# A change to a kernel

A Trainium2 kernel in Tile. Each change is traced through the code before it is run; then its result is given, and at the end why.

## The inputs

From the reference program:

~~~python
D_MODEL = 1024
BATCH = 1
SEQ = 512
DEPTH = 2
N_A = DEPTH // 2
N_B = DEPTH - N_A
POOL_WINDOWS = (2, 4, 8, 16)
N_POOL_GROUPS = len(POOL_WINDOWS)
GROUP_CH = D_MODEL // N_POOL_GROUPS
HEAD_DIM = 64
N_Q_HEADS = D_MODEL // HEAD_DIM
N_KV_HEADS = 4
Q_PER_KV = N_Q_HEADS // N_KV_HEADS
WINDOW = 128
BLOCK = 128
ROPE_THETA = 10000.0
ATTN_SCALE = 1.0 / math.sqrt(HEAD_DIM)
NEG_INF = -1e30
D_FF = 2816
CONV_WIDTH = 3
RMS_EPS = 1e-6
N_MIXERS = 2
N_A_LAYERS = (DEPTH + 1) // 2
N_B_LAYERS = DEPTH // 2
NORM_EPS = 1e-5
D_FF_2 = 4 * D_MODEL
N_MOD = 6
S5_WIDTH = D_MODEL
S5_GROUP = 16
S5_GROUPS = S5_WIDTH // S5_GROUP
S5_STATE = 64
S5_CHUNK = 128
S5_DT_MIN = 0.001
S5_DT_MAX = 0.1
M2_D_INNER = 2 * D_MODEL
M2_HEADDIM = 64
M2_HEADS = M2_D_INNER // M2_HEADDIM
M2_GROUPS = 4
M2_HPG = M2_HEADS // M2_GROUPS
M2_STATE = 128
M2_CONV = 4
M2_CHUNK = 128
M2_CONV_DIM = M2_D_INNER + 2 * M2_GROUPS * M2_STATE
M2_IN_DIM = M2_D_INNER + M2_CONV_DIM + M2_HEADS
M2_DT_MIN = 0.001
def setup_inputs(seed=0):
    out = dict(first_inputs(seed))
    for name, value in second_inputs(seed + 1).items():
        if name != "x":
            out[name + "_2"] = value
    return out
def setup_inputs(seed=0):
    import zlib
    import numpy as np
    out = dict(_drawn_inputs(seed))
    spreads = {}
    factors = {'ffn_conv_b': 3.481,
     'norm_mix_g_2': 5.718,
     'norm_mlp_g_2': 3.869,
     's5_lambda_re_2': 64.0,
     's5_lambda_im_2': 64.0,
     's5_log_dt_2': 64.0,
     's5_b_re_2': 64.0,
     's5_b_im_2': 64.0,
     's5_c_re_2': 64.0,
     's5_c_im_2': 64.0,
     's5_b_glu_2': 8.0,
     'm2_conv_b_2': 43.194,
     'm2_d_2': 52.16,
     'm2_norm_g_2': 25.917}
    for name, (base, spread) in spreads.items():
        noise = np.random.default_rng([zlib.crc32(name.encode()), seed]).standard_normal(out[name].shape)
        drawn = base * np.exp(spread * noise) if base else spread * noise
        out[name] = jnp.asarray(drawn.astype(out[name].dtype))
    for name, factor in factors.items():
        out[name] = (out[name] * factor).astype(out[name].dtype)
    return out
~~~

## The kernel

This version passes the check below. Parts that the changes do not touch are left out, as marked.

~~~python
import math
from contextlib import ExitStack, contextmanager
import numpy as np
import concourse.bass as bass
import concourse.tile as tile
from concourse import mybir
from concourse._compat import with_exitstack
from concourse.masks import make_identity
F32 = mybir.dt.float32
F32R = mybir.dt.float32r
BF16 = mybir.dt.bfloat16
I32 = mybir.dt.int32
# ... lines 13 to 17 left out
P = 128
S = 512
WC = 1024
D = 1024
KD = D // P
# ... lines 23 to 50 left out
def net_kernel(ctx: ExitStack, tc: tile.TileContext, I: dict, out: bass.AP, parts=ALL):
    nc = tc.nc
    V, A, G, T = nc.vector, nc.scalar, nc.gpsimd, nc.tensor
    cst = ctx.enter_context(tc.tile_pool(name="cst", bufs=1))
    xp = ctx.enter_context(tc.tile_pool(name="xp", bufs=1))
    wp = ctx.enter_context(tc.tile_pool(name="wp", bufs=4))
# ... lines 57 to 65 left out
    def at(s="a", dt=F32):
        return ap.tile([P, S], dt, tag="a", name=nm(s))
# ... lines 68 to 71 left out
    def psmm():
        return psm.tile([P, 512], F32, tag="mm", name=nm("mm"))
    FULL = (0, S)
# ... lines 75 to 98 left out
    def load_vecs(tiles):
# ... lines 100 to 115 left out
        def turn():
            for t0, t1, rt in rows:
                pt = psmm()
# ... lines 119 to 130 left out
    def load_x():
        with tc.tile_pool(name="xld", bufs=4) as xld:
# ... lines 133 to 138 left out
            for k in range(KD):
                pt = psmm()
# ... lines 141 to 143 left out
    def wchunk(src, perm=False, gain=None, small=False, later=None):
        _, a, b = src.shape
        n = a * b
        st = wp.tile([P, WC], F32, tag="ws", bufs=3, name=nm("ws"))
        if small:
            hi, lo = at("wh", F32R), at("wl", F32R)
        else:
            hi = wp.tile([P, WC], F32R, tag="wh", name=nm("wh"))
# ... lines 152 to 161 left out
        if perm:
# ... lines 163 to 169 left out
    def chunks(W, k0, nk, c0, ncol=256, kmax=4, gain=None, **kw):
        for k in range(0, nk, kmax):
            n = min(kmax, nk - k)
            r = (k0 + k) * P
            yield wchunk(W[r:r + n * P, c0:c0 + ncol].rearrange("(k p) n -> p k n", p=P),
                         gain=gain and (gain[0], gain[1] + k), **kw) + (k, n)
    def mm3(ps, wh, wl, xh, xl, first, last):
        T.matmul(ps, wh, xh, start=first, stop=False)
        T.matmul(ps, wh, xl, start=False, stop=False)
        return T.matmul(ps, wl, xh, start=False, stop=last).ins
    def mm_chunk(ps, ch, q, xh, xl, nk, span):
        wh, wl, k0, n = ch
        qs, ts = slice(q * P, (q + 1) * P), slice(*span)
        for k in range(n):
            ins = mm3(ps, wh[:, k, qs], wl[:, k, qs], xh[k0 + k][:, ts], xl[k0 + k][:, ts],
                      k0 + k == 0, k0 + k == nk - 1)
        return ins
    def project(W, k0, nk, c0, tiles, xh, xl, evac, **kw):
        for n in range(tiles[0], tiles[1], 2):
            ps = [psmm(), psmm()]
            for ch in chunks(W, k0, nk, c0 + n * P, **kw):
                for q in range(2):
                    mm_chunk(ps[q], ch, q, xh, xl, nk, FULL)
            for q in range(2):
                evac(n + q, ps[q], FULL)
    class Held:
        def __init__(self, runs):
            self.runs, self.ch, self.ap = runs, {}, {}
# ... lines 198 to 200 left out
        def load_apart(self, i):
            W, k0, nk, c0, apart, kw = self.runs[i]
            m = nk - apart
            self.ap[i] = [(wh, wl, k + m, n) for wh, wl, k, n in chunks(
                W, k0 + m, apart, c0, **{**kw, "kmax": 512 // kw.get("ncol", 256)}, small=True)]
        def load_run(self, i):
            W, k0, nk, c0, apart, kw = self.runs[i]
            self.ch[i] = list(chunks(W, k0, nk - apart, c0, **kw))
            if i not in self.ap:
                self.load_apart(i)
            self.ch[i] += self.ap[i]
        def run(self, hf, xh, xl, evac):
            for i, (W, k0, nk, c0, apart, kw) in enumerate(self.runs):
                if i not in self.ch:
                    self.load_run(i)
                ps, nq = psmm(), kw.get("ncol", 256) // P
                for q in range(nq):
                    for ch in self.ch[i]:
                        mm_chunk(ps[:, 256 * q:256 * q + 256], ch, q, xh, xl, nk, HALVES[hf])
                for q in range(nq):
                    evac(i, q, ps[:, 256 * q:256 * q + 256], HALVES[hf])
    class Norm:
# ... lines 223 to 225 left out
        def add(self, tile_, span):
# ... lines 227 to 230 left out
            if a not in self.seen:
                self.seen.add(a)
                if span == FULL:
# ... lines 234 to 271 left out
        line = Line()
# ... lines 273 to 278 left out
    def split(src, new):
        hi, lo = new("hi", F32R), new("lo", F32R)
        split_to(hi, lo, src, FULL)
# ... lines 282 to 286 left out
    def behind(instructions):
        with ExitStack() as stack:
            for ins in instructions:
                stack.enter_context(tc.issue_after(ins))
            yield
# ... lines 292 to 377 left out
    def vecmat(pool, W, ncb, col, done, perm=False, queue=nc.gpsimd):
# ... lines 379 to 388 left out
        for cb in range(ncb):
            acc = None
            for k in range(KD):
# ... lines 392 to 398 left out
                if k % 2:
                    yield
# ... lines 401 to 405 left out
            if perm:
# ... lines 407 to 413 left out
        yield
        total(*due)
    def ada_units(pool, i):
        if not cond_set:
# ... lines 418 to 421 left out
            yield
# ... lines 423 to 426 left out
        yield from vecmat(pool, I["ada_w_2"][i], 12, lambda k: cond[:, k:k + 1], done,
                          queue=nc.sync if i else nc.gpsimd)
        if i == 0 and s5_on:
            yield from vecmat(pool, I["s5_w_in_2"][0], 2, lambda k: md(0, 0, k),
                              lambda cb, sums: V.tensor_copy(s5c[:, 4 * cb:4 * cb + 4], sums), perm=True)
    def s5_tables(pool, dr):
# ... lines 433 to 435 left out
        far, near = ([at("s5ph").rearrange("p (g t) -> p g t", t=8) for _ in range(2)] for _ in range(2))
        yield from s5_powers(pool, dr, pr, pi, cr, ci, sg, far, near)
        yield
        vr, vi = (at("s5v").rearrange("p (t g) -> p t g", t=8) for _ in range(2))
# ... lines 440 to 443 left out
        next(mats)
        for n in range(8):
            yield from s5_phasors(dr, n, far, near)
            for _ in range(5):
                next(mats)
                yield
        yield from mats
    def s5_powers(pool, dr, pr, pi, cr, ci, sg, far, near):
# ... lines 452 to 466 left out
        def scr():
            t, o = tt("scr"), iter((0, 64, 128))
            return lambda d: t[:, (lambda i: slice(i, i + 64))(next(o))].bitcast(d)
        exp_exact(dt, scr())
        yield
        G.memset(sg[:64], -1.0)
        G.memset(sg[64:], 1.0)
# ... lines 474 to 479 left out
        yield
# ... lines 481 to 488 left out
        G.memset(pr[:, 0], 1.0)
        G.memset(pi[:, 0], 0.0)
# ... lines 491 to 514 left out
        yield
        for w in (1, 2, 4):
# ... lines 517 to 520 left out
            if w > 1:
                yield
# ... lines 523 to 525 left out
        yield
# ... lines 527 to 531 left out
        def squared(z):
            o, t = next(free), tt("cm")[:, :64]
# ... lines 534 to 540 left out
        yield
        for tab in (near, far):
            G.memset(tab[0][:, :, 0:1], 1.0)
            G.memset(tab[1][:, :, 0:1], 0.0)
            for w in (1, 2, 4):
# ... lines 546 to 551 left out
                yield
    def s5_phasors(dr, n, far, near):
# ... lines 554 to 557 left out
        for i, (a, b, c, d, op) in enumerate(((fr, nr_, fi, ni_, ALU.subtract), (fr, ni_, fi, nr_, ALU.add))):
# ... lines 559 to 563 left out
            yield
    def s5_mats(pool, dr, pr, pi, vr, vi, cr, ci, sg):
# ... lines 566 to 575 left out
        def load(gb):
            g8 = slice(8 * gb, 8 * gb + 8)
            bs = pool.tile([P, 2, 8, 16], F32, tag="bs", bufs=1, name=nm("bs"))
            for e, (u, v) in enumerate(((bre, bim), (bim, bre))):
# ... lines 580 to 582 left out
            for e, (u, v) in enumerate(((cre, cim), (cim, cre))):
# ... lines 584 to 587 left out
        yield
        for gb in range(8):
# ... lines 590 to 611 left out
            yield
            for hf in range(2):
# ... lines 614 to 624 left out
                yield
                vp, t = wide(at("vp")), wide(tt("ct"))
# ... lines 627 to 630 left out
                yield
                if len(pend) > 1:
                    s5_store(pool, dr, *pend.pop(0))
        while pend:
            s5_store(pool, dr, *pend.pop(0))
            yield
    def s5_store(pool, dr, gb, hf, cp, vp, b0, dg):
# ... lines 638 to 644 left out
        pv, pk = bgps[0](), bgps[0]()
# ... lines 646 to 653 left out
        G.tensor_tensor(dd, ident[:16, :16].unsqueeze(1).broadcast_to([16, 4, 16]),
# ... lines 655 to 657 left out
    def s5_toeplitz(pool, dr):
        for n in range(8):
# ... lines 660 to 664 left out
            yield
# ... lines 666 to 668 left out
            yield
# ... lines 670 to 690 left out
    bgps = [psmm]
    def pool_layer(fp):
        ft, sq, dh, dl, ch, xt, xr, band = [], Norm(), [], [], [], [], [], []
# ... lines 694 to 696 left out
        def start():
            A.activation(rs[:, 0:1], eps1, AF.Sqrt)
            src = I["x"].rearrange("b (t p) d -> (b t) p d", p=P)
            for t in range(4):
                a = [at("xld") for _ in range(2)]
# ... lines 702 to 707 left out
            for gi in range(4):
# ... lines 709 to 712 left out
                keep = lambda a, d, base: line(G.affine_select(
                    a, a, pattern=[[d, P]], compare_op=ALU.is_ge, fill=0.0, base=base, channel_multiplier=-d))
                line(G.memset(B, 1.0 / w))
# ... lines 716 to 718 left out
                for t in range(w - 1):
                    line(G.memset(fst[:, t:t + 1], 1.0 / (t + 1)))
# ... lines 721 to 723 left out
            for n in range(0, KD, 4):
                ch.append(wchunk(wv[:, n:n + 4, :], later=S_.setdefault("split", [])))
        def banded(hf):
# ... lines 727 to 739 left out
            for t in (2 * hf, 2 * hf + 1):
                if hf == 0:
                    stats(t)
                a = at("xr"), at("xr")
# ... lines 744 to 752 left out
            for k in range(KD):
                B = band[k // 2]
                kq = slice((k % 4) * P, (k % 4) * P + P)
                ps = psmm()
# ... lines 757 to 763 left out
                if hf == 0:
                    dh.append(at("dh", F32R))
                    dl.append(at("dl", F32R))
# ... lines 767 to 778 left out
        def tail_(hf, nxt):
# ... lines 780 to 782 left out
            for n in range(0, KD, 2):
                ps = psmm()
                wh, wl = ch[n // 4]
                for q in range(2):
# ... lines 787 to 791 left out
                    if hf == 0:
                        ft.append(tt("f") if n + q < 4 else at("f"))
# ... lines 794 to 803 left out
    def ffn_layer(l, phases, late=None, rate=3):
        win, wout = I["ffn_w_in"][l], I["ffn_w_out"][l]
        S_ = {"ah": [], "al": [], "ft": [], "sq": Norm()}
        hd = Held([(win, 0, KD, c, 0, {}) for c in (0, F1)])
# ... lines 808 to 818 left out
        def glu(j, ug, uv):
# ... lines 820 to 824 left out
            hi, lo = at("hi", F32R), at("lo", F32R)
            S_["split"], _ = split_to(hi, lo, tv, FULL)
# ... lines 827 to 838 left out
        def down(n, ps, span, first, last):
            ts = slice(*span)
            ft = S_["ft"]
            if first:
                ft.append(at("f"))
# ... lines 844 to 848 left out
        def body_():
            hh, hl = S_["pre"].hi, S_["pre"].lo
            bg[0](2)
            for ph, (j0, j1) in enumerate(phases):
# ... lines 853 to 855 left out
                for j in range(j0 if ph else 2, j1, 2):
                    pp = {(i, q): psmm() for i in range(2) for q in range(2)}
                    src = [chunks(win, 0, KD, i * F1 + j * P) for i in range(2)]
                    if final and j == j1 - 2:
                        chs = [list(c) for c in src]
                        for q in range(2):
                            for i in range(2):
                                for ch in chs[i]:
                                    mm_chunk(pp[i, q], ch, q, hh, hl, KD, FULL)
                        for i in range(len(tl.runs)):
                            tl.load_apart(i)
                    else:
                        for _ in range(2):
                            for i in range(2):
                                ch = next(src[i])
                                for q in range(2):
                                    mm_chunk(pp[i, q], ch, q, hh, hl, KD, FULL)
# ... lines 873 to 887 left out
    def rope_tables():
        fr = tt("fr")[:1, :P]
        for i in range(32):
            G.memset(fr.rearrange("o (r i) -> o r i", r=4)[:, :, i:i + 1], float(ROPE_FREQ[i]))
        sgn = cst.tile([P, 1], F32, name="sgn")
        for r in range(4):
            G.memset(sgn[32 * r:32 * r + 32], 1.0 if r % 2 else -1.0)
# ... lines 895 to 900 left out
        cos, sin = at("cos"), at("sin")
# ... lines 902 to 911 left out
    def attention_layer(cp, pa, C):
# ... lines 913 to 915 left out
        def load():
            mask = cp.tile([P, 256], F32, name="mask")
            G.memset(mask, 0.0)
            G.affine_select(mask, mask, pattern=[[-1, 256]], compare_op=ALU.is_ge, fill=-1e30, base=P,
                            channel_multiplier=1)
            G.affine_select(mask, mask, pattern=[[1, 256]], compare_op=ALU.is_gt, fill=-1e30, base=0,
# ... lines 922 to 926 left out
            G.tensor_copy(by(snk, "p (g e j) -> p g e j"), by(s0, "p (g j e) -> p g e j"))
            G.tensor_scalar(nsk, snk, -1.0, None, ALU.mult)
            kz = [at("kz") for g in range(4)]
            C.update(mask=mask, snk=snk, nsk=nsk, kz=kz)
            C["kvw"] = [list(chunks(I["w_kv"], 0, KD, c0, gain=("kv_norm_g", 0))) for c0 in (0, 256)]
# ... lines 932 to 939 left out
        def keys_values(hf):
            v = lambda a: a.rearrange("p (j t) -> p j t", j=2)
            half = lambda a: a[:, slice(*HALVES[hf])].unsqueeze(1).broadcast_to([P, 2, 256])
            pk, pv = psmm(), psmm()
            for ps, chs in zip((pk, pv), C["kvw"]):
                for q in range(2):
                    for ch in chs:
                        mm_chunk(ps[:, 256 * q:256 * q + 256], ch, q, S_["pre"].hi, S_["pre"].lo, KD, HALVES[hf])
# ... lines 948 to 957 left out
        def turn_values(hf):
            vf = C["vf", hf]
            for j in range(2):
                pt = psmm()
                for n in range(2):
                    T.transpose(pt[:, n * P:(n + 1) * P], vf[:, 256 * n + j * P:256 * n + (j + 1) * P], ident)
                v2 = at("v2")[:, :256]
                V.tensor_copy(v2, pt[:, :256])
                C.setdefault("v2", []).append(v2)
        def q_proj(g):
            ps = [psmm(), psmm()]
            chs = list(chunks(I["w_q"][0], 0, KD, g * 256, gain=("mix_pre_g", 8)))
            for q in range(2):
                for ch in chs:
                    if q or ch is not chs[0]:
                        yield
                    S_["mm"] = mm_chunk(ps[q], ch, q, S_["pre"].hi, S_["pre"].lo, KD, FULL)
# ... lines 975 to 977 left out
        def o_proj(th):
# ... lines 979 to 981 left out
            for n in range(0, KD, 2):
                ps = psmm()
                chs = list(chunks(wo, 0, KD, n * P))
                for q in range(2):
                    o = ps[:, 256 * q:256 * q + 256]
                    if n + q:
                        yield
                    for ch in chs:
                        mm_chunk(o, ch, q, hi, lo, KD, (0, 256))
                    if th == 0:
                        ft.append(at("f"))
# ... lines 993 to 1000 left out
        def body_():
            st = {}
            def scores(g, n):
# ... lines 1004 to 1025 left out
                G.tensor_tensor(s[:, :, k0:], s[:, :, k0:], rd.unsqueeze(2).broadcast_to([P, 4, nk]), ALU.mult)
                st[g, n] = s
            def turn(g, n):
                s, pts = st[g, n], []
                for hf in range(0 if n else 1, 2):
                    pt = psmm().rearrange("p (r q) -> p r q", r=4)
# ... lines 1032 to 1040 left out
            def values(g, n):
                pts = st.pop((g, n))
                th = n // 2
                if n % 2 == 0:
                    ob[g, th] = at("oh", F32R), at("ol", F32R)
                po = (psn.tile([P, 512], F32, tag="n", name=nm("po")) if n % 2 else
                      pa.tile([P, 512], F32, tag="po", name=nm("po")))
                for i, (hf, pT) in enumerate(pts):
# ... lines 1049 to 1061 left out
            def filler():
                for it in list(work_):
                    if it[1] <= done:
                        if next(it[0], order) is order:
# ... lines 1066 to 1090 left out
    def mlp_layer(i):
# ... lines 1092 to 1096 left out
            r = tt("r")
            A.activation(r, ps, AF.Relu)
            squared(r)
        def squared(r):
            G.tensor_tensor(r, r, r, ALU.mult)
            hi, lo = split(r, at)
            S_["ah"].append(hi)
            S_["al"].append(lo)
            bg[0](1)
        def head(hf, pre):
            S_["pre"] = pre
            rs = S_.setdefault("r", {})
            def evac(i, q, ps, span):
                if hf == 0:
                    rs[i, q] = tt("r")
                A.activation(rs[i, q][:, slice(*span)], ps, AF.Relu)
                if hf:
                    squared(rs.pop((i, q)))
            hd.run(hf, pre.hi, pre.lo, evac)
        def down(n, ps, span, nxt=None):
            ts = slice(*span)
            V.scalar_tensor_tensor(xT[n][:, ts], ps, md(i, 5, n), xT[n][:, ts], ALU.mult, ALU.add)
            if nxt is not None:
                nxt.add(xT[n], span)
            bg[0](1)
        def body_():
            for q in range(4):
                if q:
                    S_["ah"], S_["al"] = [], []
                project(w1, 0, KD, q * 1024, (0 if q else 2 * MLP_HEAD, 8), S_["pre"].hi, S_["pre"].lo, up)
                if q < 3:
                    project(w2, q * KD, KD, 0, (0, 8), S_["ah"], S_["al"], down)
        def tail_(hf, nxt):
            ev = lambda n, ps, span: down(n, ps, span, nxt)
            if hf == 0:
                project(w2, 3 * KD, KD, 0, (0, 2), S_["ah"], S_["al"], ev)
            tl.run(hf, S_["ah"], S_["al"], lambda i, q, ps, span: ev(2 + 2 * i + q, ps, span))
        return Layer(lambda nxt: PreNorm(nxt, eps2, (i, 3, "norm_mlp_g_2")), hd.load, head, body_, tail_,
                     lambda span, nxt, pre: None)
    def s5_layer(dr, pool, pa):
        S_ = {"gh": [None] * KD, "gl": [None] * KD}
        win, wg = I["s5_w_in_2"][0], I["s5_w_glu_2"][0]
        hd = Held([(win, 0, KD, 256 * n, KD if n == 2 else 0, {"perm": True}) for n in range(S5_HEAD)])
        g3 = lambda a: a.rearrange("p (g c) -> p g c", g=8)
        U, vt, ct, rot, xs = {}, {}, {}, {}, {}
        def tabs(n):
            if n < KD:
                vt[n] = [at("vt") for _ in range(2)]
                for i in range(2):
                    nc.gpsimd.dma_start(vt[n][i], dr["tab"][n][:, 1024 + 512 * i:1536 + 512 * i])
                rot[n] = [at("rot") for _ in range(2)]
                for i in range(2):
                    nc.sync.dma_start(rot[n][i], dr["tab"][n][:, 512 * i:512 * i + 512])
        def ctabs(n):
            if n < KD:
                ct[n] = pool.tile([P, 2, 8, P], F32, tag="ct", bufs=2, name=nm("ct"))
                nc.gpsimd.dma_start(ct[n].rearrange("p i g j -> p (i g j)"), dr["tab"][n][:, 2048:])
        def u_out(n, ps, span=FULL):
            if span[0] == 0:
                U[n] = tt("usc")
            usc = U[n]
            cs = slice(span[0] // 8, span[1] // 8)
            t = tt("us")[:, :span[1] - span[0]]
            V.tensor_tensor(t, ps, S_["pre"].rs[:, slice(*span)], ALU.mult)
            a = A.activation(usc.rearrange("p (s c) -> p s c", s=8)[:, :, cs], t.rearrange("p (c s) -> p s c", s=8),
                             AF.Identity, bias=s5c[:, n:n + 1])
            S_["lastu"] = [a.ins]
            if span[1] < S:
                return
            nc.scalar.dma_start(dr["u"][n].rearrange("s (h g c) -> (h g) s c", h=16, g=8),
                                usc.rearrange("p (s c) -> p s c", s=8))
            U[n] = at("U")
            nc.sync.dma_start(U[n], dr["u"][n].rearrange("s (h j) -> (s h) j", h=16))
        def swapped(src):
            sw = tt("sw")
            A.activation(sw[:64], src[64:], AF.Copy)
            A.activation(sw[64:], src[:64], AF.Copy)
            return sw
        def states(n):
            cs, sn = rot.pop(n)
# ... lines 1177 to 1182 stand in the diff
                S_["states"] = T.matmul(pv[:, g * 64:g * 64 + w], vt[n][g // 4][:, (g % 4) * P:(g % 4) * P + P],
                                        U[n][:, g * 64:g * 64 + w], start=True, stop=True).ins
            vt.pop(n)
            sw, t1 = swapped(pv), tt("t1")
            V.tensor_tensor(t1, pv, cs, ALU.mult)
            V.tensor_tensor(sw, sw, sn, ALU.mult)
            V.tensor_tensor(t1, t1, sw, ALU.subtract)
            st = tt("st")
            V.tensor_tensor_scan(st, dec, t1, 0.0, ALU.mult, ALU.add)
# ... lines 1192 to 1199 stand in the diff
            py = pa.tile([P, 512], F32, tag="py", bufs=1, name=nm("py"))
            for g in range(8):
                w = min(P, 512 - g * 64)
                o = py[:, g * 64:g * 64 + w]
                T.matmul(o, ct[n][:, 1, g], U[n][:, g * 64:g * 64 + w], start=True, stop=False)
                S_["last"] = T.matmul(o, ct[n][:, 0, g], xs[n][:, g * 64:g * 64 + w], start=False, stop=True).ins
            ct.pop(n), U.pop(n), xs.pop(n)
            ys = tt("ys")
            A.activation(ys, py, AF.Copy)
            nc.scalar.dma_start(dr["y"][n].rearrange("g (j c) -> j g c", c=64), g3(ys))
        def gelu(n):
            yf = tt("yf")
            nc.sync.dma_start(yf, dr["y"][n].rearrange("g (h j) -> (g h) j", h=16))
            A.activation(yf, yf, AF.Gelu_apprx_tanh)
            nat = yf.rearrange("p (s c) -> p c s", s=8)
            hi, lo = at("gh", F32R), at("gl", F32R)
            c3 = lambda a: a.rearrange("p (c s) -> p c s", s=8)
            A.activation(c3(hi), nat, AF.Copy)
            G.tensor_tensor(c3(lo), nat, f(c3(hi)), ALU.subtract)
            S_["gh"][n], S_["gl"][n] = hi, lo
        def load():
            hd.load()
            tabs(0)
            ctabs(0)
            tabs(1)
        def head(hf, pre):
            S_["pre"] = pre
            hd.run(hf, pre.hi, pre.lo, lambda i, q, ps, span: u_out(2 * i + q, ps, span))
        def glu_mm(pp, chs, ks):
            for i in range(2):
                for ch in chs[i]:
                    wh, wl, k0, n = ch
                    for q in range(2):
                        for k in range(n):
                            if k0 + k in ks:
                                qs = slice(q * P, (q + 1) * P)
                                mm3(pp[2 * i + q], wh[:, k, qs], wl[:, k, qs], S_["gh"][k0 + k], S_["gl"][k0 + k],
                                    k0 + k == 0, k0 + k == KD - 1)
        def glu(n, pv, pg, span, nxt=None):
            ts = slice(*span)
            sgm = tt("sgm")[:, ts]
            A.activation(sgm, pg, AF.Sigmoid, bias=vc("s5_b_glu_2", KD + n))
            V.scalar_tensor_tensor(sgm, pv, vc("s5_b_glu_2", n), sgm, ALU.add, ALU.mult)
            V.scalar_tensor_tensor(xT[n][:, ts], sgm, md(0, 2, n), xT[n][:, ts], ALU.mult, ALU.add)
            if S_["nxt"] is not None:
                S_["nxt"].add(xT[n], span)
        def body_():
            hh, hl = S_["pre"].hi, S_["pre"].lo
            tabs(2)
            tabs(3)
            def project_u(j):
                ps = [psmm(), psmm()]
                for ch in chunks(win, 0, KD, j * P, perm=True):
                    for q in range(2):
# ... lines 1254 to 1267 stand in the diff
                if n == 0:
                    stack = ExitStack()
                    for ins in S_["lastu"]:
                        stack.enter_context(tc.issue_after(ins))
                if n < KD:
                    states(n)
                    tabs(n + 4)
                    ctabs(n + 1)
                if n == 0:
                    stack.close()
                if 0 <= n - 1 < KD:
                    outputs(n - 1)
                if 0 <= n - 2 < KD:
                    gelu(n - 2)
                if n >= 5:
                    with tc.issue_after(S_["last"]):
                        glu_mm(pp, c0, range(gk, n - 4))
                    gk = n - 4
            S_["gk"] = gk
            S_["pp"], S_["c0"] = pp, c0
        def tail_(hf, nxt):
            S_["nxt"] = nxt
            gh, gl = S_["gh"], S_["gl"]
            if hf == 0:
                glu_mm(S_["pp"], S_["c0"], range(S_["gk"], KD))
                for q in range(2):
                    glu(q, S_["pp"][q], S_["pp"][2 + q], FULL)
                for n in (2, 4):
                    pp = [psmm() for _ in range(4)]
                    cv, cg = chunks(wg, 0, KD, n * P), chunks(wg, 0, KD, D + n * P)
                    for _ in range(2):
                        for i, src in enumerate((cv, cg)):
                            ch = next(src)
                            for q in range(2):
                                mm_chunk(pp[2 * i + q], ch, q, gh, gl, KD, FULL)
                    for q in range(2):
                        glu(n + q, pp[q], pp[2 + q], FULL)
            if hf == 0:
                S_["wg"] = [list(chunks(wg, 0, KD, i * D + 6 * P)) for i in range(2)]
            pp = [psmm(), psmm()]
            for i in range(2):
                for q in range(2):
                    for ch in S_["wg"][i]:
                        mm_chunk(pp[i][:, 256 * q:256 * q + 256], ch, q, gh, gl, KD, HALVES[hf])
            for q in range(2):
                glu(6 + q, pp[0][:, 256 * q:256 * q + 256], pp[1][:, 256 * q:256 * q + 256], HALVES[hf])
        return Layer(lambda nxt: PreScale(nxt, eps2, modulate=(0, 0, "norm_mix_g_2")), load, head, body_, tail_,
                     lambda span, nxt, pre: None)
    def ssd_layer(pool, dpool, pa):
        win, wout = I["m2_w_in_2"][0], I["m2_w_out_2"][0]
        S_ = {"nxt": None}
        dtc, bc0, cc0 = 5152 - P, 2048 + 16 * P, 2048 + 20 * P
        kw8 = {"ncol": P, "kmax": KD}
        hd = Held([(win, 0, KD, c, 0, kw8) for c in (dtc, bc0, cc0)])
        tl = Held([(wout, 12, 4, n * P, 0, {}) for n in range(0, KD, 2)])
        C = {}
        Y = {}
        h8 = lambda a: a.rearrange("p (r d) -> p r d", r=8)
        def pb():
            return pa.tile([P, 512], F32, tag="b", bufs=3, name=nm("pb"))
        def load():
            tri = pool.tile([P, P], F32, name="tri")
            G.memset(tri, 0.25)
            G.affine_select(tri, tri, pattern=[[1, P]], compare_op=ALU.is_ge, fill=0.0, base=0,
                            channel_multiplier=-1)
            dtb = pool.tile([P, 1], F32, name="dtb")
            alog = pool.tile([P, 1], F32, name="alog")
            for c in range(4):
                nc.sync.dma_start(dtb[32 * c:32 * c + 32], I["m2_dt_bias_2"].rearrange("o h -> h o"))
                nc.sync.dma_start(alog[32 * c:32 * c + 32], I["m2_a_log_2"].rearrange("o h -> h o"))
            dv = pool.tile([P, 32], F32, name="dv")
            nc.sync.dma_start(dv, I["m2_d_2"].broadcast_to([P, 32]))
            na = pool.tile([P, 1], F32, name="na")
            exp_exact(alog, lambda d: pool.tile([P, 1], d, tag="sa", bufs=3, name=nm("sa")))
            V.tensor_scalar(na, alog, -1.0, None, ALU.mult)
            C.update(tri=tri, dtb=dtb, dv=dv, na=na)
            hd.load()
        def sm(name):
            return pool.tile([P, P], F32, tag=name, name=nm(name))
        def steps_dt(pd):
# ... lines 1348 to 1355 left out
            exp_exact(e, lambda d: next(it)[:, :P].bitcast(d))
# ... lines 1357 to 1377 left out
            for i, a in enumerate((dt, acs, e)):
# ... lines 1379 to 1393 left out
        def bc_evac(g, pb_, pc_):
            bf, cf, bt = at("bf"), at("cf"), at("bt")
# ... lines 1396 to 1402 left out
        def proj_bc(g):
            hh, hl = S_["pre"].hi, S_["pre"].lo
            ps = []
            for c0 in (bc0 + g * P, cc0 + g * P):
                ps.append(psmm())
                for ch in chunks(win, 0, KD, c0, **kw8):
                    mm_chunk(ps[-1], ch, 0, hh, hl, KD, FULL)
                yield
            bc_evac(g, *ps)
        def proj_x(g):
            hh, hl = S_["pre"].hi, S_["pre"].lo
            xs = Y[g]["xs"] = [at("xs") for _ in range(4)]
            for n in (0, 2):
                ps = [psmm(), psmm()]
                for ch in chunks(win, 0, KD, 2048 + g * 512 + n * P):
                    for q in range(2):
                        mm_chunk(ps[q], ch, q, hh, hl, KD, FULL)
                    yield
                for q in range(2):
# ... lines 1422 to 1426 left out
                    for c in range(4):
                        d = xs[c][:, (n + q) * P:(n + q + 1) * P]
# ... lines 1429 to 1432 left out
        def proj_z(g):
            hh, hl = S_["pre"].hi, S_["pre"].lo
            pz = [psmm() for _ in range(4)]
            for wh, wl, k0, n in chunks(win, 0, KD, g * 512, ncol=512, kmax=2):
                for t in range(4):
                    ts = slice(t * P, (t + 1) * P)
                    for k in range(n):
                        kk = k0 + k
                        T.matmul(pz[t], hh[kk][:, ts], wh[:, k], start=kk == 0, stop=False)
                        T.matmul(pz[t], hh[kk][:, ts], wl[:, k], start=False, stop=False)
                        T.matmul(pz[t], hl[kk][:, ts], wh[:, k], start=False, stop=kk == KD - 1)
                    if t % 2:
                        yield
            gate = Y[g]["gate"] = []
            for t in range(4):
                gt = at("gate")
# ... lines 1449 to 1451 left out
        def wout_steps(g):
            y = Y[g]
            for n in range(0, 8, 2):
                ps = [psmm(), psmm()]
                for ch in chunks(wout, 4 * g, 4, n * P):
                    for q in range(2):
                        mm_chunk(ps[q], ch, q, y["yh"], y["yl"], 4, FULL)
                for q in range(2):
                    o_evac(n + q, ps[q], FULL)
                yield
# ... lines 1462 to 1468 left out
        def st1(i):
# ... lines 1470 to 1486 left out
            G.tensor_tensor(ab, ab, cbm.unsqueeze(1).broadcast_to([P, 8, P]), ALU.mult)
            xd = tt("xd")
            G.tensor_tensor(h8(xd), h8(y["xs"][c]), bcast(tm[:, 0], o), ALU.mult)
            xe = None
            if c < 3:
                xe = tt("xe")
                G.tensor_tensor(h8(xe), h8(y["xs"][c]), bcast(tm[:, 2], o), ALU.mult)
            y[c] = [ab, decb, xd, xe]
        def st2(i):
# ... lines 1496 to 1514 left out
            if c < 3:
# ... lines 1516 to 1520 left out
                else:
                    G.tensor_tensor(h8(ns), h8(state), decb.unsqueeze(2).broadcast_to([P, 8, 64]), ALU.mult)
# ... lines 1523 to 1525 left out
            G.tensor_tensor(h8(sk), h8(y["xs"][c]), bcast(C["dv"], 8 * g), ALU.mult)
# ... lines 1527 to 1553 left out
        def st4(i):
# ... lines 1555 to 1558 left out
            if c == 0:
                y["yh"] = [at("yh", F32R) for _ in range(4)]
                y["yl"] = [at("yl", F32R) for _ in range(4)]
# ... lines 1562 to 1581 left out
        def run(gen, n=None):
            while n is None or n > 0:
                if next(gen, gen) is gen:
# ... lines 1585 to 1611 left out
    class Background:
        def __init__(self):
            self.gens = []
        def __call__(self, n):
            for g in list(self.gens):
                for _ in range(n):
                    if next(g, self) is self:
# ... lines 1619 to 1623 left out
    def finish(last, span, fin, gf):
        dst = out.rearrange("b (t p) d -> (b t) p d", p=P)
        for t in range(span[0] // P, span[1] // P):
# ... lines 1627 to 1629 left out
            for hf in range(2):
                pt = psmm()
# ... lines 1632 to 1689 left out
    def end_tables():
        work.drain()
        close("stk", "psb")
        bgps[0] = psmm
# ... lines 1694 to 1794 left out
~~~

## The check

Each version is built for the chip and then run in the instruction-level simulator with its race detector on. The run must end, and the outputs must be finite and agree with the reference within bounds. A version can fail by a data race, a semaphore race, a deadlock, NaN or inf, wrong values, a read of memory that it has not written, or a refusal by the build. The simulator fills memory that was never written with NaN and refuses most reads of bytes that still belong to an earlier tile. Tile gives a tile its slot at its first write; tiles of one tag take their slots in the order in which the code first writes them, while other ready work may be reordered; a deadlock over slots is found when the kernel is built.

## Change 1, to the kernel above

~~~diff
--- before.py
+++ after.py
@@ -1177,6 +1177,8 @@
             dec = tt("dec")
             G.tensor_copy(g3(dec), dr["r8"][:, 8 * n:8 * n + 8].unsqueeze(2).broadcast_to([P, 8, 64]))
             G.memset(g3(dec)[:, :, 0:1], 0.0)
+            x_ = at("xs")
+            G.memset(g3(x_)[:, :, 0:1], 0.0)
             pv = pa.tile([P, 512], F32, tag="pv", bufs=2, name=nm("pv"))
             for g in range(8):
                 w = min(P, 512 - g * 64)
@@ -1192,8 +1194,6 @@
             sw = swapped(st)
             V.tensor_tensor(st, st, cs, ALU.mult)
             V.tensor_tensor(sw, sw, sn, ALU.mult)
-            x_ = at("xs")
-            G.memset(g3(x_)[:, :, 0:1], 0.0)
             V.tensor_tensor(g3(x_)[:, :, 1:], g3(st)[:, :, :63], g3(sw)[:, :, :63], ALU.add)
             xs[n] = x_
         def outputs(n):
@@ -1254,14 +1254,26 @@
                         mm_chunk(ps[q], ch, q, hh, hl, KD, FULL)
                 for q in range(2):
                     u_out(j + q, ps[q])
+            def project_steps(j):
+                ps = [psmm(), psmm()]
+                for i, ch in enumerate(last_w):
+                    for q in range(2):
+                        mm_chunk(ps[q], ch, q, hh, hl, KD, FULL)
+                        if i:
+                            u_out(j + q, ps[q])
+                        yield
             for j in range(2 * S5_HEAD, KD - 2, 2):
                 project_u(j)
             pp = None
             gk = 0
             for n in range(KD + 2):
                 if n == 1:
+                    last_w = list(chunks(win, 0, KD, (KD - 2) * P, perm=True))
+                    last_u = project_steps(KD - 2)
+                if 1 <= n < 5:
                     with tc.issue_after(S_["states"]):
-                        project_u(KD - 2)
+                        next(last_u, None)
+                if n == 5:
                     pp = [psmm() for _ in range(4)]
                 if n == 2:
                     c0 = [list(chunks(wg, 0, KD, c)) for c in (0, D)]
~~~

### Trace

1. The diff, hunk by hunk.
   - Hunk 1 adds `x_ = at("xs")` and `G.memset(g3(x_)[:, :, 0:1], 0.0)` after the `dec` memset and before `pv`. It touches tag "a" and the G queue.
   - Hunk 2 removes the same two lines from just before the add into `x_`.
   - Hunk 3 adds the generator `project_steps(j)`: two `psmm()` banks (tag "mm"), the chunks in `last_w`, and `u_out` on the second chunk.
   - Hunk 3 also splits the `n == 1` body. `last_w` is loaded at n = 1, one generator step runs at n = 1 to 4 behind `S_["states"]`, and `pp` moves from n = 1 to n = 5.

2. Hunks 1 and 2: is `x_` fully written before it is read? `g3` gives [128, 8, 64] on 512 columns. The memset writes column 0 of each of the 8 groups, and the add writes `[:, :, 1:]` from 63 columns of `st` and `sw`. Together that is all 512 columns. The reader is `xs[n][:, g * 64:g * 64 + w]` in `outputs(n)`, one trip later. G and V write disjoint columns of one tile, and Tile records both as writers for the matmul. The memset is SBUF only, so GpSimd is allowed. Nothing uninitialised appears.

3. Does the move change the order of first writes in tag "a"? Inside `states`, no other `at(` call is printed: `dec`, `sw`, `t1` and `st` come from `tt`, and `pv` from `pa`. `x_` therefore stays after whatever preceded `states(n)` and before the vt and rot tiles of `tabs(n + 4)`. Its slot may now be asked for while `vt[n]` and `rot[n]` still have readers to come. Those readers (the pv matmuls, `V.tensor_tensor(t1, pv, cs, ...)`, the mults of `st` and `sw`) do not read `x_`, so no cycle runs through it.

4. Hunk 3, the step count. `chunks(win, 0, KD, ...)` with KD = 8 and kmax = 4 yields two chunks, k = 0..3 and 4..7.
   - n = 1: i=0, q=0; ps[0] gets k = 0..3, start at k = 0.
   - n = 2: i=0, q=1; ps[1] likewise.
   - n = 3: i=1, q=0; ps[0] gets k = 4..7, stop at k = 7, then `u_out(6, ps[0])`.
   - n = 4: i=1, q=1; ps[1] is finished, then `u_out(7, ps[1])`.

   There are four yields and four calls for n in 1..4, and `u_out` stands before the yield, so U[7] is produced inside the fourth call.

5. Do U[6] and U[7] arrive before use? `states(6)` and `states(7)` run at n = 6 and 7, and `outputs` later still. `U[n] = at("U")` is bound at n = 3 and n = 4. No KeyError or stale name follows. `S_["lastu"]` is read only at n = 0, from the head or an earlier `project_u`, and the later overwrite is not read in the printed code.

6. Is an accumulation group left open over two trips safe in PSUM? ps[0] is open from n = 1 to n = 3 while pv and py groups run with `start=True`. The PSUM page of the Trainium skill says a starting matmul clears the written bits of its whole 2 KiB bank. Each [128, 512] fp32 tile is exactly one bank, and pv, py, ps[0] and ps[1] are separate live tiles, so none clears another's bits. The sums stay whole. The V read of ps[0] at n = 3 touches a different bank from the ps[1] matmuls.

7. `pp` at n = 5: is it needed earlier? The only uses in the loop are under `if n >= 5`, with the first range `range(0, 1)`; `gk` becomes 1. `pp` is created earlier in the same trip. Its four banks are first written after ps[0] and ps[1] were, and the last readers of those, the `t` multiplies in `u_out`, do not depend on `pp`. The number of "mm" slots is left out, but the old code had the same order: two ps, then four pp. At n = 5 `gh[0]` exists, as `gelu(0)` ran at n = 2.

8. The weight slots: `wh` has four buffers (`wp` has bufs=4). `last_w` takes two at n = 1. At n = 2, `c0` asks for four chunks, after generator step 2. Six chunks meet four slots.
   - c0's first two take free slots once earlier weights are gone.
   - The third needs last_w[0], whose last reader is the n = 2 step, already coded.
   - The fourth needs last_w[1], whose readers are the steps of n = 3 and n = 4, coded after it.

   Can those readers wait on the fourth c0 chunk? They need last_w[1], `hh`/`hl`, the open ps banks, and the NoSync place behind the matmuls of `states(2)` and `states(3)`. Those matmuls need vt, U and a pv slot. A pv slot is freed by `swapped(pv)` and the t1 multiply, none of which reads c0. c0 is first read at n = 5. The next "wh" requests are in `tail_`. The staging tag "ws" has three buffers, and its next user is also after c0. So the write of the fourth chunk waits, other ready work passes it, and no cycle closes. It would close only if the blocked split were put on an engine's queue ahead of `swapped`; Tile reorders other ready work, so this is not indicated. The split lines are left out.

9. Longer life of `hh` and `hl`: the old code released all 16 at n = 1. Now k = 0..3 go after n = 2, and k = 4..7 after n = 4. If they sit in tag "a" (the lines are left out), can a request ahead of the n = 4 step starve? That step sits behind `states(3)`, which needs vt[3] from `tabs(3)`, requested before the loop. If vt[3] had to wait, `states(0)` frees vt[0] and rot[0] without any later "a" tile. The mults that free rot[n] do not need `x_`, so progress does not hang on `hh`.

   Rough live count, with 16 for hh/hl, 6 U (if S5_HEAD is 3) and 16 tables: 38 at loop start, 39 with xs0. At n = 1 it is about 40 before U[0] and xs0 are released, and 8 hi/lo tiles go at n = 2. The old peak was nearly the same, with U[6] and U[7] requested at n = 1. The slot count is left out, so this is not proved, but no cycle is seen.

10. Order in tag "a": U[6] now comes before xs3 and U[7] before xs4. Does xs3, waiting behind U[6], block U[6]'s producer? U[6] needs ps[0] of the n = 3 step, behind `states(2)`, then `t` and `usc` from `tt`, then the DRAM write. None of it needs xs3. `states(2)`'s matmuls need no xs either.

11. DRAM: the write to `dr["u"][6]` on the scalar queue and its read on sync remain a tracked pair inside `u_out`. No order is left to the queue, and the two accesses are unchanged.

12. Weighing. Names, step counts, accumulation flags, PSUM banks and coverage of `x_` all close. Two slot questions remain, the `wh` ring and the longer life of `hh`/`hl`; both waits lead to work that does not depend on the waiter. The riskiest new access is the fourth c0 chunk writing the slot of last_w[1]. It is closed by `if n >= 5:` in front of `glu_mm(pp, c0, ...)`, as nothing the n = 3 and n = 4 steps need reads c0. The forecast is that the version will pass; if it fails, the likeliest way is a slot deadlock at build.

Verdict before the run: it passes the check (chance of passing: 77 in 100).

### Result

The version passed the check. It also gave the right result on a Trainium2 chip.

## Why change 1 passed

A near version deadlocked:

~~~text
DeadlockException: Deadlock detected!
Tile wh_2140_11377 (needed by I-11380, InstActivation from kernel.py::166) is waiting for a slot of tag 'wh' of pool 'wp' (bufs=4); all of that tag's slots are held by wh_2111_11287, wh_2114_11293, wh_2117_11299, wh_2120_11305.
Tile ws_2243_11931 (needed by I-11934, InstDMACopy from kernel.py::154) is waiting for a slot of tag 'ws' of pool 'wp' (bufs=3); all of that tag's slots are held by ws_2139_11376, ws_2237_11871, ws_2240_11901.
Tile pv_2184_11553 (needed by I-11554, InstMatmult from kernel.py::1185) is waiting for a slot of tag 'pv' of pool 's5ps' (bufs=2); all of that tag's slots are held by pv_2147_11406, pv_2167_11491.
[cut]
~~~

From that version to this one:

~~~diff
--- before.py
+++ after.py
@@ -1257,5 +1257,5 @@
             def project_steps(j):
                 ps = [psmm(), psmm()]
-                for i, ch in enumerate(chunks(win, 0, KD, j * P, perm=True)):
+                for i, ch in enumerate(last_w):
                     for q in range(2):
                         mm_chunk(ps[q], ch, q, hh, hl, KD, FULL)
@@ -1269,4 +1269,5 @@
             for n in range(KD + 2):
                 if n == 1:
+                    last_w = list(chunks(win, 0, KD, (KD - 2) * P, perm=True))
                     last_u = project_steps(KD - 2)
                 if 1 <= n < 5:
~~~

The weak place is tag `wh` of pool `wp`, with four slots (`bufs=4`). Tiles of one tag are first written in code order, and `c0 = [list(chunks(wg, 0, KD, c)) for c in (0, D)]` asks for four of them at n = 2. No `c0` chunk is read before `if n >= 5:`. Those for k = 0..3 are held until the n = 8 phase, which `with tc.issue_after(S_["last"]):` puts behind `outputs(7)`, a reader of U[7]; those for k = 4..7 are held until the last phase of `gh`, which needs U[7].

In the passing version `last_w = list(chunks(win, ...))` asks for both remaining projection chunks at n = 1, ahead of `c0`. The steps at n = 3 and n = 4 then already own their weights. If the last `c0` chunk has to wait for `last_w[1]`, it waits on work that needs nothing from `c0`.

The near version's `enumerate(chunks(win, ...))` is lazy: its second chunk is requested at n = 3, after all four of `c0`. The message shows `wh_2140_11377` waiting while `wh_2111`, `wh_2114`, `wh_2117` and `wh_2120` hold every slot; these are the second chunk and the four `c0` chunks. The name numbers, counted in code order, put 2111 to 2120 just ahead of `states(2)` and 2140 just ahead of `u_out(6)` and `pv_2147` of `states(3)`. The second chunk must precede U[6] and U[7], while no `c0` chunk is freed before matmuls that need U[7] or stand behind one that does, so the wait closes on itself. The rule comes from Tile's slot order and the message.

The trace in hindsight. The forecast was right. Step 8 decided it: `last_w takes two at n = 1`, six chunks on four slots, and the n = 3 and n = 4 steps need only chunks requested ahead of `c0`.

Step 12 names the wrong closing line: "It is closed by `if n >= 5:`". The near version has that guard too and deadlocked; late reading is what lets `c0` hold its slots. The line that closes it is the eager `last_w = list(...)`.

Recounted and right: four steps for n = 1 to 4, six chunks, 38 tiles at loop start if S5_HEAD is 3. The pass settles step 7's unseen "mm" count and step 9's unseen tag "a" count, both resting on left-out lines, for the build; the chip gave the right result.

To carry over. When a projection is spread over loop trips as a generator, check whether its weight chunks are requested lazily: one requested after tiles of the same tag that fill the ring, and whose release depends on that projection, deadlocks the build.
